# A change to a kernel

A Trainium2 kernel in Tile. Each change is traced through the code before it is run; then its result is given, and at the end why.

## The inputs

From the reference program:

~~~python
D_MODEL = 1024
BATCH = 1
SEQ = 1024
DEPTH = 1
N_HEADS = 8
N_KV_HEADS = 2
HEAD_DIM = 64
ATTN_WIDTH = N_HEADS * HEAD_DIM
KV_WIDTH = N_KV_HEADS * HEAD_DIM
WINDOW = 128
ATTN_BLOCK = 128
CONV_CH = 512
CONV_WIDTH = 31
Q_END = ATTN_WIDTH
K_END = Q_END + KV_WIDTH
V_END = K_END + KV_WIDTH
CONV_END = V_END + 2 * CONV_CH
IN_WIDTH = CONV_END + 2 * D_MODEL
N_EXPERTS = 32
TOP_K = 4
D_EXPERT = D_MODEL
SWIGLU_ALPHA = 1.702
SWIGLU_LIMIT = 7.0
MOE_BLOCK = 128
LN_EPS = 1e-5
DEEPNORM_ALPHA = (2 * DEPTH) ** 0.25
DEEPNORM_BETA = (8 * DEPTH) ** -0.25
kernel_name = "hybrid_swa_sink_conformer_moe_deepnorm"
_drawn_inputs = setup_inputs
def setup_inputs(seed: int = 0) -> dict:
    key = jax.random.key(seed)
    ks = jax.random.split(key, 24)
    def nrm(k, shape, scale):
        return jax.random.normal(k, shape, jnp.float32) * scale
    x = nrm(ks[0], (BATCH, SEQ, D_MODEL), 1.0)
    col_scale = jnp.ones((IN_WIDTH,), jnp.float32).at[K_END:V_END].set(DEEPNORM_BETA)
    w_in = nrm(ks[1], (DEPTH, D_MODEL, IN_WIDTH), D_MODEL ** -0.5) * col_scale
    b_in = nrm(ks[2], (DEPTH, IN_WIDTH), 0.02)
    attn_sinks = nrm(ks[3], (DEPTH, N_HEADS), 0.5)
    w_attn_br = nrm(ks[4], (DEPTH, ATTN_WIDTH, D_MODEL), ATTN_WIDTH ** -0.5 * DEEPNORM_BETA)
    conv_w = nrm(ks[5], (DEPTH, CONV_WIDTH, CONV_CH), CONV_WIDTH ** -0.5)
    conv_b = nrm(ks[6], (DEPTH, CONV_CH), 0.02)
    conv_ln_g = 1.0 + nrm(ks[7], (DEPTH, CONV_CH), 0.02)
    conv_ln_b = nrm(ks[8], (DEPTH, CONV_CH), 0.02)
    w_conv_br = nrm(ks[9], (DEPTH, CONV_CH, D_MODEL), CONV_CH ** -0.5 * DEEPNORM_BETA)
    b_conv_br = nrm(ks[10], (DEPTH, D_MODEL), 0.02)
    w_o = nrm(ks[11], (DEPTH, D_MODEL, D_MODEL), D_MODEL ** -0.5 * DEEPNORM_BETA)
    ln1_g = 1.0 + nrm(ks[12], (DEPTH, D_MODEL), 0.02)
    ln1_b = nrm(ks[13], (DEPTH, D_MODEL), 0.02)
    w_router = nrm(ks[14], (DEPTH, D_MODEL, N_EXPERTS), D_MODEL ** -0.5)
    b_router = nrm(ks[15], (DEPTH, N_EXPERTS), 0.01)
    w_up = nrm(ks[16], (DEPTH, N_EXPERTS, D_MODEL, 2 * D_EXPERT), D_MODEL ** -0.5)
    b_up = nrm(ks[17], (DEPTH, N_EXPERTS, 2 * D_EXPERT), 0.02)
    w_down = nrm(ks[18], (DEPTH, N_EXPERTS, D_EXPERT, D_MODEL), D_EXPERT ** -0.5 * DEEPNORM_BETA)
    b_down = nrm(ks[19], (DEPTH, N_EXPERTS, D_MODEL), 0.02)
    ln2_g = 1.0 + nrm(ks[20], (DEPTH, D_MODEL), 0.02)
    ln2_b = nrm(ks[21], (DEPTH, D_MODEL), 0.02)
    return {"x": x, "w_in": w_in, "b_in": b_in, "attn_sinks": attn_sinks, "w_attn_br": w_attn_br,
            "conv_w": conv_w, "conv_b": conv_b, "conv_ln_g": conv_ln_g, "conv_ln_b": conv_ln_b,
            "w_conv_br": w_conv_br, "b_conv_br": b_conv_br, "w_o": w_o, "ln1_g": ln1_g, "ln1_b": ln1_b,
            "w_router": w_router, "b_router": b_router, "w_up": w_up, "b_up": b_up,
            "w_down": w_down, "b_down": b_down, "ln2_g": ln2_g, "ln2_b": ln2_b}
def setup_inputs(seed=0):
    import zlib
    import numpy as np
    out = dict(_drawn_inputs(seed))
    spreads = {}
    factors = {'b_in': 5.049,
     'attn_sinks': 8.0,
     'conv_b': 5.464,
     'conv_ln_g': 7.29,
     'conv_ln_b': 8.0,
     'b_conv_br': 3.73,
     'b_router': 4.316,
     'b_up': 8.0,
     'b_down': 6.532,
     'ln2_g': 2.951,
     'ln2_b': 2.749}
    for name, (base, spread) in spreads.items():
        noise = np.random.default_rng([zlib.crc32(name.encode()), seed]).standard_normal(out[name].shape)
        drawn = base * np.exp(spread * noise) if base else spread * noise
        out[name] = jnp.asarray(drawn.astype(out[name].dtype))
    for name, factor in factors.items():
        out[name] = (out[name] * factor).astype(out[name].dtype)
    return out
~~~

## The kernel

This version passes the check below. Parts that the changes do not touch are left out, as marked.

~~~python
import math
from contextlib import ExitStack
import concourse.bass as bass
import concourse.tile as tile
from concourse import mybir
from concourse.masks import make_identity
from concourse._compat import with_exitstack
F32 = mybir.dt.float32
F32R = mybir.dt.float32r
BF16 = mybir.dt.bfloat16
I32 = mybir.dt.int32
U32 = mybir.dt.uint32
# ... lines 13 to 15 left out
PSUM = bass.MemoryType.PSUM
DRAM = bass.MemoryType.DRAM
P = 128
S = 1024
D = 1024
NB = 8
KC = 8
NE = 32
TOPK = 4
# ... lines 25 to 32 left out
SIGC = float(1.0 / (1.0 + math.exp(-SWA * LIM)))
NPX = 64
NSL = 24
COLS = 6
LNK = 0
SPL = (1, 0)
FIRST = 3
NORD = 7
MID = 16
T_AT, RT, LOG, SEL = (18, 22), 2, 6, 9
TQ = 9
TA, TB, TC, TD, TE = 0, 2, 3, 7, 2
AHEAD = 6
BROW, BC, ACTB, XG = 2, 3, 3, 3
V_AT, S_AT = (2, 3, 4, 5, 7), (0, 3)
CAPS = [320, 288, 256, 256, 256, 256, 192, 192, 192, 160, 160, 160, 160, 128, 128, 128,
        128, 128, 128, 96, 96, 96, 96, 96, 96, 64, 64, 64, 64, 64, 64, 64]
# ... lines 50 to 55 stand in the diff
                              ln1_b, w_router, b_router, w_up, b_up, w_down, b_down, ln2_g, ln2_b, out):
    nc = tc.nc
    x, w_in, b_in = x[0], w_in[0], b_in
    w_attn_br, w_conv_br, w_o = w_attn_br[0], w_conv_br[0], w_o[0]
    conv_w, w_router = conv_w[0], w_router[0]
    w_up, b_up, w_down, b_down = w_up[0], b_up[0], w_down[0], b_down[0]
    out = out[0]
    const = ctx.enter_context(tc.tile_pool(name="const", bufs=1))
    dram = ctx.enter_context(tc.tile_pool(name="dram", bufs=1, space=DRAM))
    ident = const.tile([P, P], F32, name="ident")
    make_identity(nc, ident)
    eps_t = const.tile([P, 1], F32, name="eps_t")
    nc.vector.memset(eps_t, EPS)
    hd = dram.tile([S + P, D], F32, name="hd")
    yd = dram.tile([S + P, D], F32, name="yd")
    bud = {w: dram.tile([NE, 2 * D], F32, name=f"bud{w}") for w in (P, 32)}
    xti = dram.tile([P, 2], I32, name="xti")
    tab = dram.tile([NE * TR, 2], F32, name="tab")
    def split(hi, lo, src):
        nc.scalar.activation(hi, src, AF.Copy)
        nc.vector.tensor_tensor(lo, src, hi.bitcast(F32), op=ALU.subtract)
# ... lines 77 to 80 left out
    def acc(name):
        return ps.tile([P, 512], F32, name=name, tag="acc", bufs=5)
    def trp(name):
        return ps.tile([P, 512], F32, name=name, tag="tr", bufs=3)
    class Expert:
        def __init__(self, pfx, cap, ev, idx, fast=True):
            self.pfx, self.cap, self.ev = pfx, cap, ev
            self.m, self.gi, self.si = idx
            full, rest = divmod(cap, P)
            self.blocks = [(P, i * P) for i in range(full)]
            c = full * P
            for w in (64, 32):
                if rest & w:
                    self.blocks.append((w, c))
                    c += w
            self.nb = len(self.blocks)
            self.split = fast and full > 0
            self.keep = any(w < P for w, c in self.blocks)
            self.raw, self.held, self.hi, self.lo, self.bias = {}, {}, {}, {}, {}
            self.xg, self.x = {}, {}
# ... lines 101 to 104 left out
        def t(self, tag, name, shape, dt=F32, bufs=2):
            return mo.tile(list(shape), dt, name=f"{self.pfx}{name}", tag=tag, bufs=bufs)
        def fetch(self, row=None):
            if row is None:
                row = self.ev(nc.gpsimd) * TR
            for i, (w, c) in enumerate(self.blocks):
                for g in range(P // w):
                    nc.gpsimd.dma_start(self.m[g * w:(g + 1) * w, i, :], tab[bass.ds(row + c, w), :])
        def indices(self):
            r = slice(0, self.nb)
            nc.vector.tensor_copy(self.gi[:, r], self.m[:, r, 0])
            for i, (w, c) in enumerate(self.blocks):
                if w < P:
                    nc.vector.tensor_scalar(self.si[:, i:i + 1], self.m[:, i, 0:1], float(P // w),
                                            (g32 if w == 32 else g64), op0=ALU.mult, op1=ALU.add)
        def gather(self, i):
            w = self.blocks[i][0]
            xg = self.xg[i] = self.t("xg", f"xg{i}", [P, D], bufs=XG)
            nc.gpsimd.indirect_dma_start(out=xg[:w, :], out_offset=None, in_=hd[:, :],
                                         in_offset=bass.IndirectOffsetOnAxis(ap=self.gi[:w, i:i + 1], axis=0))
        def x_T(self, i):
            w = self.blocks[i][0]
            if w == P and self.split:
                self.x[i] = tuple(self.t(f"x{a}{w}", f"x{a}{i}", [P, KC, w], F32R) for a in "hl")
            else:
                self.x[i] = (self.t(f"xh{w}", f"xr{i}", [P, KC, w]),)
            n = 4 if w == P else 8
            for k0 in range(0, KC, n):
                t = trp(f"{self.pfx}xt{i}{k0}")
                for k in range(n):
                    nc.tensor.transpose(t[:, k * w:(k + 1) * w], self.xg[i][:w, (k0 + k) * P:(k0 + k + 1) * P],
                                        ident[:w, :w])
                tv = t[:, :n * w].rearrange("p (k t) -> p k t", k=n)
                if len(self.x[i]) == 2:
                    split(self.x[i][0][:, k0:k0 + n, :], self.x[i][1][:, k0:k0 + n, :], tv)
                else:
                    nc.scalar.activation(self.x[i][0][:, k0:k0 + n, :], tv, AF.Copy)
        def load(self, s):
            ev = self.ev()
            self.raw[s], self.held[s] = [], []
            for h in range(2):
                raw = self.wslot(s, f"w{s}{h}")
                if s < 8:
                    v, k = s // 4, 2 * (s % 4) + h
                    src = w_up[bass.ds(ev, 1), k * P:(k + 1) * P, v * S:(v + 1) * S]
                else:
                    src = w_down[bass.ds(ev, 1), (s - 8) * 256:(s - 7) * 256, :].rearrange(
                        "e (p j) n -> p (e j) n", j=2)[:, h, :]
                nc.sync.dma_start(raw, src)
                self.raw[s].append(raw)
        def wslot(self, s, name, dt=F32):
# ... lines 156 to 159 left out
            self.held[s].append(i)
            return mo.tile([P, D], dt, name=f"{self.pfx}{name}", tag=f"W{i}", bufs=1)
        def split_w(self, s, h):
            if self.split:
# ... lines 164 to 166 left out
                if not self.keep:
                    wraw.add(self.held[s][0])
                    wfree.append(self.held[s].pop(0))
                self.hi.setdefault(s, []).append(hi)
                self.lo.setdefault(s, []).append(lo)
        def load_row(self, u):
            if any(w == P for w, c in self.blocks):
                row = self.brow[u] = self.t("brow", f"br{u}", [1, 512], bufs=BROW)
                nc.gpsimd.dma_start(row, bud[P][bass.ds(self.ev(nc.gpsimd), 1), u * 512:(u + 1) * 512])
        def load_bias(self, v):
            for i, (w, c) in enumerate(self.blocks):
                if w < P:
                    ng = P // w
                    bg = self.bias[v, i] = self.t(f"bg{w}", f"bg{i}{v}", [P, 8 * w])
                    src = bud[P if w == 64 else 32][bass.ds(self.ev(nc.gpsimd), 1), v * S:(v + 1) * S].rearrange(
                        "e (g n) -> e g n", g=ng)
                    for g in range(ng):
                        nc.gpsimd.dma_start(bg[g * w:(g + 1) * w], src[:, g].to_broadcast([w, 8 * w]))
        def bias_of(self, u):
            if u in self.brow:
                bc = self.t("bc", f"bc{u}", [P, 512], bufs=BC)
                nc.gpsimd.partition_broadcast(bc, self.brow.pop(u))
                for i, (w, c) in enumerate(self.blocks):
                    if w == P:
                        self.bias[u // 2, i, u % 2] = bc
        def mm(self, s, before=None):
            if s < 8 and s % 4 == 0 or s == 8:
                self.acc = [[acc(f"{self.pfx}{'d' if s == 8 else 'u'}{s}{i}{h}") for h in range(2 if w == P else 1)]
                            for i, (w, c) in enumerate(self.blocks)]
            raw, hi, lo = self.raw.pop(s), self.hi.pop(s, None), self.lo.pop(s, None)
            for i, (w, c) in enumerate(self.blocks):
                if before:
                    before(i)
                lhs = self.x[i] if s < 8 else self.aT[i]
                ng = P // w
                for kk in range(2):
                    k = 2 * (s % 4) + kk if s < 8 else 2 * (s - 8) + kk
                    st, sp = k == 0, k == KC - 1
                    if w == P and self.split:
                        terms = [(lhs[0], hi[kk]), (lhs[0], lo[kk]), (lhs[1], hi[kk])]
                    else:
                        terms = [(lhs[0], raw[kk])]
                    if w == P:
                        for h in range(2):
                            for j, (a, b) in enumerate(terms):
                                nc.tensor.matmul(self.acc[i][h], a[:, k, :], b[:, h * 512:(h + 1) * 512],
                                                 start=st and j == 0, stop=sp and j == len(terms) - 1)
                    else:
                        for j, (a, b) in enumerate(terms):
                            for g in range(ng):
                                if s < 8 and w == 32:
                                    rhs = b.rearrange("p (a f b t) -> p a b f t", a=2, b=2, t=2)[:, g // 2, g % 2]
                                else:
                                    rhs = b[:, g * 8 * w:(g + 1) * 8 * w]
                                nc.tensor.matmul(self.acc[i][0][g * w:(g + 1) * w, :8 * w], a[:, k, :], rhs,
                                                 start=st and j == 0, stop=sp and j == len(terms) - 1)
            wfree.extend(self.held.pop(s))
        def swiglu(self, v, i, h=0):
            w = self.blocks[i][0]
# ... lines 226 to 229 left out
            nc.vector.tensor_tensor(tt, self.acc[i][h][:, :n], self.bias[(v, i, h) if w == P else (v, i)], op=ALU.add)
            sg = self.t("sg", f"sg{v}{i}{h}", [P, n // 2])
            nc.scalar.activation(sg, tt[:, 0::2], AF.Sigmoid, scale=SWA)
            ln = tt[:, 1::2]
            nc.vector.tensor_scalar(ln, ln, 1.0 - LIM, 1.0 + LIM, op0=ALU.max, op1=ALU.min)
            nc.vector.scalar_tensor_tensor(ln, tt[:, 0::2], LIM, ln, op0=ALU.min, op1=ALU.mult)
            nc.vector.scalar_tensor_tensor(self.act[v, i][:, h * 256:h * 256 + n // 2], sg, SIGC, ln, op0=ALU.min,
                                           op1=ALU.mult)
        def swiglus(self, v):
            for i, (w, c) in enumerate(self.blocks):
                for h in range(2 if w == P else 1):
                    self.swiglu(v, i, h)
        def act_T(self, v, i):
            w = self.blocks[i][0]
            if v == 0:
                if w == P and self.split:
                    self.aT[i] = tuple(self.t(f"a{a}{w}", f"a{a}{i}", [P, KC, w], F32R) for a in "hl")
                else:
                    self.aT[i] = (self.t(f"ah{w}", f"ar{i}", [P, KC, w]),)
            t = trp(f"{self.pfx}aT{i}{v}")
            nq = w // 32
            k0 = 4 * v
            av = self.act[v, i].rearrange("p (g f j) -> p g j f", f=P, j=min(w // 32, 2))
            for q in range(nq):
                nc.tensor.transpose(t[:, q * P:(q + 1) * P], av[:, q // 2, q % 2, :] if w == P else av[:, 0, q, :],
                                    ident)
            if w == 64:
                tv = t[:, :2 * P].rearrange("p (j g t) -> p g j t", j=2, g=2)
                dst = [a[:, k0:k0 + 4, :].rearrange("p (g j) t -> p g j t", g=2) for a in self.aT[i]]
            else:
                tv = t[:, :nq * P].rearrange("p (k t) -> p k t", t=w)
                dst = [a[:, k0:k0 + 4, :] for a in self.aT[i]]
            if len(dst) == 2:
                split(dst[0], dst[1], tv)
            else:
                nc.scalar.activation(dst[0], tv, AF.Copy)
        def scale_out(self, i):
            w = self.blocks[i][0]
            n = D * w // P
            ys = self.ys[i] = self.t(f"ys{w}", f"ys{i}", [P, n])
            for h, a in enumerate(self.acc[i]):
                m = min(n, 512)
                nc.scalar.activation(ys[:, h * m:(h + 1) * m], a[:, :m], AF.Copy, scale=self.m[:, i, 1:2])
        def scatter(self):
            for i, (w, c) in enumerate(self.blocks):
                nc.gpsimd.indirect_dma_start(out=yd.rearrange("t (c d) -> (t c) d", c=P // w),
                                             out_offset=bass.IndirectOffsetOnAxis(
                                                 ap=(self.gi if w == P else self.si)[:, i:i + 1], axis=0),
                                             in_=self.ys.pop(i), in_offset=None, compute_op=ALU.add)
    with ExitStack() as dctx:
        dn = dctx.enter_context(tc.tile_pool(name="dn", bufs=1))
        wctx = ExitStack()
        wp = wctx.enter_context(tc.tile_pool(name="wp", bufs=2))
# ... lines 283 to 287 left out
            return ps.tile([P, 512], F32, name=name, tag="mm", bufs=3)
# ... lines 289 to 293 left out
        class Unit:
            def __init__(self, name, srcs, nk, y, post):
                self.name, self.srcs, self.nk, self.y, self.post_of = name, srcs, nk, y, post
            def load(self):
                self.raw = wp.tile([P, self.nk, P], F32, name="wraw" + self.name, tag="wraw", bufs=2)
                for dst, src in self.srcs:
                    nc.sync.dma_start(self.raw[dst], src)
# ... lines 301 to 304 left out
            def mm(self, h, hooks={}):
                t = mmps(f"{self.name}_{h}")
                yh, yl = self.y()
                for k in range(self.nk):
                    if k in hooks:
                        hooks[k]()
                    mm3(t, self.wh[:, k, :], self.wl[:, k, :], yh[k][:, halves[h]], yl[k][:, halves[h]], k == 0,
                        k == self.nk - 1)
                self.o = getattr(self, "o", []) + [t]
# ... lines 314 to 325 left out
        QM = dn.tile([P, KC, S], F32, name="qkv", tag="QM")
# ... lines 327 to 352 left out
        A, SG = [], {}
# ... lines 354 to 364 left out
        GT, M, GB = {}, [], {}
# ... lines 366 to 371 left out
        def post_ya(c):
            def post(h, sl, t):
                if not M:
                    M.append(dn.tile([P, KC, S], F32, name="merged", tag="QM"))
# ... lines 376 to 453 left out
        it = slot("C2", "it", shape=(96, tq, 2))
# ... lines 455 to 506 left out
        C = []
# ... lines 508 to 533 left out
        def scores(b, cs=(0, 2)):
            k0, W = keys(b)
# ... lines 536 to 553 left out
        def softmax(b):
            k0, W = keys(b)
# ... lines 556 to 563 left out
            for j in range(8):
                nc.scalar.activation(sc[j][:, :W], sc[j][:, :W], AF.Exp, bias=nm[:, j:j + 1],
                                     accum_out=dsum[:, j:j + 1])
            DS[b] = es, dsum
        def normalise(b):
            k0, W = keys(b)
# ... lines 570 to 681 left out
        todo = {30: [lambda: taps(8)], 31: [ln_sums], 32: [ln_center, ln_squares], 33: [ln_sumsq], 34: [ln_rstd],
# ... lines 683 to 725 left out
        M = M[0]
        wctx.close()
        wp = dctx.enter_context(tc.tile_pool(name="wp2", bufs=2, reuse_waits="tile"))
        rt = ctx.enter_context(tc.tile_pool(name="rt", bufs=1, side="right", reuse_waits="tile"))
        LG = []
        for i, ap in enumerate((ln1_g, ln1_b)):
            row = slot(f"C{i}", f"lrow{i}", shape=(1, D))
            nc.sync.dma_start(row, ap)
            bc = slot(f"A{i}", f"lbc{i}")
# ... lines 735 to 747 left out
        before = rt.tile([P, P], BF16, name="before")
        nc.gpsimd.memset(before, 1.0)
        nc.gpsimd.affine_select(before, before, pattern=[[1, P]], compare_op=ALU.is_gt, fill=0.0, base=0,
                                channel_multiplier=-1)
# ... lines 752 to 754 left out
               rt.tile([P, NE, 4], I32, name="si"))
# ... lines 756 to 770 left out
        nc.gpsimd.tensor_scalar(ida, ident, ALPHA, None, op0=ALU.mult)
# ... lines 772 to 783 left out
        MS, ST, RG, WO, YB, DST = {}, {}, {}, {}, {}, {}
# ... lines 785 to 798 left out
                ST[b] = wp.tile([P, 2, 6], F32, name=f"st{b}", tag="st")
            WO[b, h] = t
        def wo_post(b, h):
            sl = halves[h]
            nc.vector.scalar_tensor_tensor(HB[b][:, sl], HB[b][:, sl], ALPHA, WO[b, h], op0=ALU.mult, op1=ALU.add)
            nc.vector.bn_stats(ST[b][:, h, :], HB[b][:, sl])
        def ln1(b, mid=None):
            hb = HB[b]
            mv = wp.tile([P, 2], F32, name=f"mv{b}", tag="mv")
            nc.vector.bn_aggr(mv, ST[b])
            rstd = wp.tile([P, 1], F32, name=f"rstd{b}", tag="rstd")
            nc.scalar.activation(rstd, mv[:, 1:2], AF.Sqrt, bias=eps_t)
            if mid:
                mid()
            nc.vector.reciprocal(rstd, rstd)
            for sl in halves:
                nc.vector.scalar_tensor_tensor(hb[:, sl], hb[:, sl], mv[:, 0:1], LG[0][:, sl], op0=ALU.subtract, op1=ALU.mult)
                nc.vector.scalar_tensor_tensor(hb[:, sl], hb[:, sl], rstd, LG[1][:, sl], op0=ALU.mult, op1=ALU.add)
# ... lines 817 to 820 left out
        def route_T(b, is_=range(2)):
# ... lines 822 to 824 left out
            for i in is_:
                t = ps.tile([P, 512], F32, name=f"hTp{b}{i}", tag="s", bufs=2)
                for k in range(4):
                    nc.tensor.transpose(t[:, k * P:(k + 1) * P], HB[b][:, (4 * i + k) * P:(4 * i + k + 1) * P], ident)
                nc.scalar.activation(hT[:, 4 * i:4 * i + 4, :], t.rearrange("p (k t) -> p k t", k=4), AF.Copy)
        def route(b):
            hT = HT.pop(b)
            t = ps.tile([P, 512], F32, name=f"lgp{b}", tag="o", bufs=1)
            for k in range(KC):
                g = slice(k % 4 * NE, (k % 4 + 1) * NE)
# ... lines 835 to 838 left out
        def select(b):
            t, part = LGP.pop(b)
# ... lines 841 to 844 left out
            ng, ex, es = sm(b, "ng", [1]), sm(b, "ex", [TOPK]), sm(b, "esum", [1])
            nc.vector.max(top, lgt)
            nc.vector.tensor_scalar(ng, top[:, 0:1], -1.0, None, op0=ALU.mult)
            nc.scalar.activation(ex, top[:, :TOPK], AF.Exp, bias=ng, accum_out=es)
# ... lines 849 to 851 left out
            nc.vector.tensor_tensor(e4, iota0[:, None, :].to_broadcast([P, TOPK, NE]),
                                    tif[:, :, None].to_broadcast([P, TOPK, NE]), op=ALU.is_equal)
            nc.vector.tensor_reduce(mk, e4.rearrange("p k e -> p e k"), axis=AX.X, op=ALU.add)
# ... lines 855 to 857 left out
            else:
                (nc.vector if b < NB - 1 else nc.gpsimd).tensor_tensor(CM[:, b + 1, :], CM[:, b, :], mk, op=ALU.add)
            RG[b] = (e4, ex, es, tif)
        def rank(b):
            e4, ex, es, tif = RG[b]
# ... lines 863 to 866 left out
            nc.vector.reciprocal(es, es)
            nc.vector.tensor_scalar(REC[:, b, :, 1], ex, es, None, op0=ALU.mult)
            e4r, rk, dst = sm(b, "e4r", [TOPK, NE]), sm(b, "rk", [TOPK]), sm(b, "dst", [TOPK], I32)
            nc.vector.tensor_tensor(e4r, e4, t[:, None, :NE].to_broadcast([P, TOPK, NE]), op=ALU.mult)
            nc.vector.tensor_reduce(rk, e4r, axis=AX.X, op=ALU.add)
            nc.vector.scalar_tensor_tensor(dst, tif, float(TR), rk, op0=ALU.mult, op1=ALU.add)
            RG[b], DST[b] = e4, dst
        def place(b):
            for k in range(TOPK):
                nc.gpsimd.indirect_dma_start(out=tab[:, :], out_offset=bass.IndirectOffsetOnAxis(
                    ap=DST[b][:, k:k + 1], axis=0), in_=REC[:, b, k, :], in_offset=None)
        def weigh(b):
            e4 = RG[b]
            e4g, rg = sm(b, "e4g", [TOPK, NE]), sm(b, "rg", [3, NE], F32R)
            nc.vector.tensor_tensor(e4g, e4, REC[:, b, :, 1][:, :, None].to_broadcast([P, TOPK, NE]), op=ALU.mult)
            gt = sm(b, "gt", [NE])
            nc.vector.tensor_reduce(gt, e4g.rearrange("p k e -> p e k"), axis=AX.X, op=ALU.add)
            eng = nc.gpsimd if b < NB - 2 else nc.vector
            eng.tensor_copy(rg[:, 0:2, :], gt[:, None, :].to_broadcast([P, 2, NE]))
            eng.tensor_tensor(rg[:, 2, :], gt, rg[:, 0, :].bitcast(F32), op=ALU.subtract)
            RG[b] = rg
        def ranks_T(b):
            n = 3 * NE
            t = ps.tile([P, 512], F32, name=f"rgp{b}", tag="o", bufs=1)
            nc.tensor.transpose(t[:n, :P], RG[b].rearrange("p g e -> p (g e)").bitcast(F32), ident)
            nc.scalar.activation(RGT[:n, b, :], t[:n, :P], AF.Copy)
# ... lines 893 to 895 left out
        def y_init(b):
            yi = slot("O3" if b == NB - 1 else f"O{4 + b % 2}", f"yi{b}")
            for h, sl in enumerate(halves):
                nc.vector.scalar_tensor_tensor(yi[:, sl], HB[b][:, sl], ALPHA, YB[b, h], op0=ALU.mult, op1=ALU.add)
            (nc.sync if b < NB - 3 else nc.scalar).dma_start(yd[b * P:(b + 1) * P, :], yi)
        def y_ps(b, tag):
            for h, sl in enumerate(halves):
# ... lines 903 to 905 left out
        def y_out(b):
            yi = slot(f"O{4 + b % 2}", f"yi{b}")
            for h, sl in enumerate(halves):
                nc.scalar.activation(yi[:, sl], YB[b, h], AF.Copy)
            nc.scalar.dma_start(yd[b * P:(b + 1) * P, :], yi)
# ... lines 911 to 917 left out
        def order():
            t = OR["t"]
            krow, kcol, cmp = small("krow", [NE, NE]), small("kcol", [NE, 1]), small("cmp", [NE, NE])
            nc.vector.scalar_tensor_tensor(krow, t[:NE, 0:NE], float(NE), rev[:NE], op0=ALU.mult, op1=ALU.add)
            nc.vector.scalar_tensor_tensor(kcol, t[:NE, NE:NE + 1], float(NE), rcol, op0=ALU.mult, op1=ALU.add)
            nc.vector.tensor_scalar(cmp, krow, kcol, None, op0=ALU.is_gt)
            erank = OR["rank"] = small("erank", [NE, 1])
            nc.vector.tensor_reduce(erank, cmp, axis=AX.X, op=ALU.add)
# ... lines 926 to 928 left out
        nc.gpsimd.tensor_scalar(rcol, prt[:NE], -1.0, float(NE - 1), op0=ALU.mult, op1=ALU.add)
        bcol = small("bcol", [NE, 2, P])
        nc.gpsimd.tensor_copy(bcol[:, 1, :], prt[:NE].to_broadcast([NE, P]))
        gated = [0]
        def expert_of(j):
            ev = {}
            def value(eng=None):
                key = gated[0], eng
                if key not in ev:
                    src = (ids, ids2)[gated[0]]
                    ev[key] = (eng or nc.sync).value_load(src[0:1, j:j + 1], min_val=0, max_val=NE - 1)
                return ev[key]
            return Expert(f"p{j}", CAPS[j], value, [t[:, j] for t in IDX])
        ex = [expert_of(j) for pair in PAIRS for j in pair]
        wo_load(2)
        wo_split(0)
        for b in range(NB):
            last = b == NB - 1
            if 1 <= b < NB - 2:
                wo_load(b + 2)
            wo_mm(b, 0, dict(zip(T_AT, (lambda: route_T(b - 1, (0,)), lambda: route_T(b - 1, (1,))))) if b else {})
            wo_post(b, 0)
            if b == 1:
                nc.scalar.activation(bd[:3 * NE], bdr[:3 * NE], AF.Copy)
                nc.gpsimd.tensor_tensor(bd[NE:2 * NE], bdr[NE:2 * NE], bd[NE:2 * NE].bitcast(F32), op=ALU.subtract)
            if not last:
                wo_split(b + 1)
            sel = {RT: lambda: ranks_T(b - 2) if b > 1 else None, LOG: lambda: route(b - 1), SEL: lambda: select(b - 1)} if b else {}
            if not last:
# ... lines 958 to 969 left out
        b = NB - 1
# ... lines 971 to 982 left out
        nc.scalar.activation(ids, t[0:1, 64:64 + NE], AF.Copy)
# ... lines 984 to 992 left out
        weigh(b)
        ranks_T(b)
        y_mm(b, 0)
        y_mm(b, 1)
        y_init(b)
        for e in ex[:2]:
            e.fetch()
            e.indices()
        t = ps.tile([P, 512], F32, name="ccol_ps", tag="o", bufs=1)
        ccol = small("ccol", [NE, 1])
        nc.tensor.matmul(t[:NE, 0:1], CM[:, NB, :], onesb[:, 0:1], start=True, stop=True)
        nc.vector.tensor_copy(ccol, t[:NE, 0:1])
    mctx = ExitStack()
    mo = mctx.enter_context(tc.tile_pool(name="mo", bufs=2, reuse_waits="tile"))
    ps = ctx.enter_context(tc.tile_pool(name="mps", bufs=2, space=PSUM, reuse_waits="tile"))
    wfree, wraw = list(range(NSL)), set()
# ... lines 1009 to 1015 stand in the diff
        nsplit = 0
        def fits(g):
            free, q, nl = len(wfree) - 2, nsplit, nloaded + 1
            if free < 0:
                return False
            for t in range(g + 1, total):
                while t >= 0 and q < min(2 * t + AHEAD, 2 * total):
                    if q // 2 >= nl:
                        return free >= 2
                    e = G[q // 2][0]
                    if e.split:
                        free -= 2
                        if free < 0:
                            return False
                        free += not e.keep
                    q += 1
                if t >= 0:
                    e = G[t][0]
                    free += (6 if e.keep else 4) if e.split else 2
            return True
        def split_ahead(g, n=AHEAD):
            nonlocal nsplit
            while nsplit < min(2 * g + n, 2 * total):
                t = nsplit // 2
                G[t][0].split_w(G[t][1], nsplit % 2)
                nsplit += 1
        def load_ahead(g):
            nonlocal nloaded
            while nloaded < total and fits(g):
                G[nloaded][0].load(G[nloaded][1])
                nloaded += 1
        def overflow():
            t = trp("scnt_ps")
# ... lines 1049 to 1051 left out
            nc.vector.tensor_tensor(over, t[:, 0:NE], capr, op=ALU.subtract)
# ... lines 1053 to 1055 left out
            for m in range(1, S // P):
                nc.vector.scalar_tensor_tensor(nx, over, float(m * P), nx, op0=ALU.is_gt, op1=ALU.add)
# ... lines 1058 to 1060 left out
                nc.vector.tensor_tensor(cum2[:, d:], cum[:, d:], cum[:, :NE - d], op=ALU.add)
                cum, cum2 = cum2, cum
            nc.vector.tensor_copy(nxi, cum[0:1, NE - 1:NE])
            xcol = small("xcol", [P, 3])
            nc.vector.tensor_scalar(cum2, cum, prt, None, op0=ALU.is_le)
            nc.vector.tensor_reduce(xcol[:, 1:2], cum2, axis=AX.X, op=ALU.add)
            nc.vector.tensor_tensor(cum, cum, nx, op=ALU.subtract)
            nc.vector.scalar_tensor_tensor(cum, cum, -float(P), capr, op0=ALU.mult, op1=ALU.add)
            nc.vector.tensor_scalar(nx, iota0, xcol[:, 1:2], None, op0=ALU.is_equal)
            nc.vector.tensor_tensor(idr, idr, nx, op=ALU.mult)
            nc.vector.tensor_reduce(xcol[:, 0:1], idr, axis=AX.X, op=ALU.add)
            nc.vector.tensor_tensor(cum, cum, nx, op=ALU.mult)
            nc.vector.tensor_reduce(xcol[:, 2:3], cum, axis=AX.X, op=ALU.add)
            nc.vector.scalar_tensor_tensor(xcol[:, 2:3], prt, float(P), xcol[:, 2:3], op0=ALU.mult, op1=ALU.add)
            nc.vector.scalar_tensor_tensor(xcol[:, 1:2], xcol[:, 0:1], float(TR), xcol[:, 2:3], op0=ALU.mult, op1=ALU.add)
            nc.vector.tensor_scalar(xcol[:, 1:2], xcol[:, 1:2], float(NE * TR - P), None, op0=ALU.min)
# ... lines 1077 to 1085 stand in the diff
        g0 = {e.pfx: pos[e.pfx, 0] for e in ex}
        tpos = [g0[e.pfx] - 2 - e.nb + i for e, i in blocks]
        for n, e in enumerate(ex):
            p = g0[e.pfx] - 4 * (n % 2)
            if n > 1:
                at(p - 16, e.fetch)
                at(p - 13, e.indices)
            for v in range(2):
                q = pos[e.pfx, 4 * v]
                at(q - 4, e.load_bias, v)
                at(q - 4, e.load_row, 2 * v)
                at(q - 3, e.load_row, 2 * v + 1)
                at(q, e.bias_of, 2 * v)
                at(q + 1, e.bias_of, 2 * v + 1)
                at(q + 3, e.swiglus, v)
# ... lines 1101 to 1108 stand in the diff
                at(max(tpos[n - XG], f - 12), e.gather, i)
        for n, (e, i) in enumerate(blocks):
            if e is not ex[0]:
                at(tpos[n], e.x_T, i)
        def behind(g):
            for f, a in sorted(todo.pop(g, ()), key=lambda fa: rank_of.index(fa[0].__name__)):
                f(*a)
        for g in range(FIRST):
            G[g][0].load(G[g][1])
            nloaded += 1
        for e, i in blocks[:XG]:
            e.gather(i)
        nc.gpsimd.tensor_copy(ids2, ids)
        gated[0] = 1
        load_ahead(-3)
        split_ahead(0, 1)
        e = ex[0]
        e.x_T(0)
        split_ahead(-1)
        for g in sorted(g for g in todo if g < 0):
            behind(g)
        nc.vector.tensor_copy(bcol[:, 0, :], ccol[0:NE].to_broadcast([NE, P]))
        for g, (e, s) in enumerate(G):
            split_ahead(g)
            e.mm(s, (lambda i: e.x_T(i) if i else None) if g == 0 else None)
            if g == 200:
# ... lines 1135 to 1196 stand in the diff
_OUTS = [((1, S, D), 'float32')]
def kernel(**inputs):
    import numpy as _np
    import concourse.bacc as _bacc
    import concourse.tile as _tile
    from concourse import mybir as _mybir
    from concourse.bass_utils import run_bass_kernel_spmd as _run
    nc = _bacc.Bacc("TRN2", target_bir_lowering=False, num_devices=1)
    arrays, args = {}, []
    for name in _INS:
        a = _np.ascontiguousarray(inputs[name])
        arrays[f"in_{name}_dram"] = a
        args.append(nc.dram_tensor(f"in_{name}_dram", a.shape, _mybir.dt.from_np(a.dtype), kind="ExternalInput").ap())
    for i, (shape, dtype) in enumerate(_OUTS):
        dt = _mybir.dt.from_np(_np.dtype(dtype))
        args.append(nc.dram_tensor(f"out_{i}_dram", shape, dt, kind="ExternalOutput").ap())
# ... lines 1213 to 1216 left out
~~~

## The check

Each version is built for the chip and then run in the instruction-level simulator with its race detector on. The run must end, and the outputs must be finite and agree with the reference within bounds. A version can fail by a data race, a semaphore race, a deadlock, NaN or inf, wrong values, a read of memory that it has not written, or a refusal by the build. The simulator fills memory that was never written with NaN and refuses most reads of bytes that still belong to an earlier tile. Tile gives a tile its slot at its first write; tiles of one tag take their slots in the order in which the code first writes them, while other ready work may be reordered; a deadlock over slots is found when the kernel is built. The race detector takes semaphore waits and drains, with what follows from them, as order. Queue order serves between TensorE's matmuls and transposes, except in the row-tile case below; on another engine it does not order a compute instruction's write after an earlier compute instruction's read, whatever the distance. It also counts as data races, when nothing orders them, two engines on one PSUM bank and 32-partition quadrant, reads included; two matmuls from different row tiles of one tiling mode into one bank and quadrant; and two Pool instructions in which different Q7 cores both read or both write the same 16 partitions, the cores being counted from each operand's start partition. A wait on an engine's compute instruction covers its earlier compute instructions. Most reads of SBUF or PSUM bytes last written under another tensor's name are refused, padding included.

## Change 1, to the kernel above

~~~diff
--- before.py
+++ after.py
@@ -50,6 +50,7 @@
 PAIRS = [(6, 31), (1, 30), (13, 19), (2, 29), (9, 14), (7, 20), (21, 22), (0, 28), (15, 23), (3, 27), (10, 16), (8, 24),
          (11, 17), (4, 26), (12, 18), (5, 25)]
 TR = 9 * P
+FDVE = (0, 4)
 @with_exitstack
 def kernel_body(ctx: ExitStack, tc: tile.TileContext, x, w_in, b_in, attn_sinks, w_attn_br,
                               conv_w, conv_b, conv_ln_g, conv_ln_b, w_conv_br, b_conv_br, w_o, ln1_g,
@@ -1009,7 +1010,8 @@
     with tc.manual_schedule():
         NS = 12
         pairs = [(ex[n], ex[n + 1]) for n in range(0, NE, 2)]
-        G = [(e, 4 * ph + s) for pair in pairs for ph in range(3) for e in pair for s in range(4)]
+        G = [(e, 4 * ph + s) for pair in pairs[:-1] for ph in range(3) for e in pair for s in range(4)]
+        G += [(e, s) for e in pairs[-1] for s in range(NS)]
         total = len(G)
         pos = {(e.pfx, s): g for g, (e, s) in enumerate(G)}
         nloaded = 0
@@ -1077,9 +1079,83 @@
             xci = small("xci", [P, 2], I32)
             nc.vector.tensor_copy(xci, xcol[:, 0:2])
             nc.sync.dma_start(xti[:, :], xci)
+        last = ex[-1]
+        assert [w for w, c in last.blocks] == [64]
+        FY, F = {}, {}
+        HALVES = (slice(0, 512), slice(512, 1024))
+        in_halves = lambda ap: ap.rearrange("t (c d) -> (t c) d", c=2)
+        def fin_const():
+            for i, ap in enumerate((ln2_g, ln2_b)):
+                t = F["w", i] = mo.tile([P, D], F32, name=f"l2w{i}", tag="xg", bufs=XG)
+                nc.gpsimd.dma_start(t, ap.to_broadcast([P, D]))
+            for i, ap in enumerate((ln2_g, ln2_b)):
+                t = F["h", i] = mo.tile([P, 512], F32, name=f"l2h{i}", tag="bc", bufs=BC)
+                for h, sl in enumerate(HALVES):
+                    nc.gpsimd.dma_start(t[h * 64:(h + 1) * 64], ap[:, sl].to_broadcast([64, 512]))
+            av, df = (mo.tile([P, P], F32, name=n, tag=n, bufs=1) for n in ("f_av", "f_df"))
+            for h in range(2):
+                nc.vector.tensor_tensor(av[:, h * 64:(h + 1) * 64], ident[:, 0:64], ident[:, 64:128], op=ALU.add)
+            nc.vector.tensor_scalar(av, av, 0.5, None, op0=ALU.mult)
+            nc.vector.tensor_tensor(df, ident, av, op=ALU.subtract)
+            F["av"], F["df"] = av, df
+            F["s"] = mo.tile([P, 4, NB], F32, name="f_s", tag="f_s", bufs=1)
+        def fin_gather():
+            F["y"] = mo.tile([P, 512], F32, name="yg", tag="ys64", bufs=2)
+            nc.gpsimd.indirect_dma_start(out=F["y"], out_offset=None, in_=in_halves(yd),
+                                         in_offset=bass.IndirectOffsetOnAxis(ap=last.si[:, 0:1], axis=0))
+        def fin_load(b, tag, pfx="fy"):
+            FY[b] = mo.tile([P, D], F32, name=f"{pfx}{b}", tag=tag, bufs=1 if tag[0] == "W" else 2)
+            nc.gpsimd.dma_start(FY[b], yd[b * P:(b + 1) * P, :])
+        def fin_stats(b, dve=False):
+            y, s = FY[b], F["s"][:, :, b:b + 1]
+            if dve:
+                st = mo.tile([P, 2, 6], F32, name=f"fst{b}", tag="fst")
+                for h, sl in enumerate(HALVES):
+                    nc.vector.bn_stats(st[:, h, :], y[:, sl])
+                mv = mo.tile([P, 2], F32, name=f"fmv{b}", tag="fmv")
+                nc.vector.bn_aggr(mv, st)
+                nc.vector.tensor_scalar(s[:, 1], mv[:, 0:1], -1.0, None, op0=ALU.mult)
+                nc.vector.tensor_scalar(s[:, 2], mv[:, 1:2], float(D), None, op0=ALU.mult)
+            else:
+                for i, f in enumerate((AF.Copy, AF.Square)):
+                    o = mo.tile([P, D], F32, name=f"fo{b}{i}", tag="ys128")
+                    if i == 0:
+                        nc.scalar.activation(o, y, AF.Copy, accum_out=s[:, 0])
+                        nc.scalar.activation(s[:, 1], s[:, 0], AF.Copy, scale=-1.0 / D)
+                    else:
+                        nc.scalar.activation(o, y, AF.Square, bias=s[:, 1], accum_out=s[:, 2])
+            nc.vector.scalar_tensor_tensor(y, y, s[:, 1], F["w", 0], op0=ALU.add, op1=ALU.mult)
+        def fin_out(*bs):
+            s = F["s"][:, :, bs[0]:bs[-1] + 1]
+            nc.scalar.activation(s[:, 3], s[:, 2], AF.Sqrt, bias=eps_t, scale=1.0 / D)
+            nc.vector.reciprocal(s[:, 3], s[:, 3])
+            for b in bs:
+                y = FY.pop(b)
+                nc.vector.scalar_tensor_tensor(y, y, F["s"][:, 3, b:b + 1], F["w", 1], op0=ALU.mult, op1=ALU.add)
+                nc.sync.dma_start(out[b * P:(b + 1) * P, :], y)
+        def fin_slots():
+            y = F["y"]
+            nc.vector.scalar_tensor_tensor(y, last.acc[0][0], last.m[:, 0, 1:2], y, op0=ALU.mult, op1=ALU.add)
+            st = mo.tile([P, 6], F32, name="fsts", tag="fst")
+            nc.vector.bn_stats(st, y)
+            mv = mo.tile([P, 2], F32, name="fmvs", tag="fmv")
+            nc.vector.bn_aggr(mv, st)
+            t = trp("fsp")
+            nc.tensor.matmul(t[:, 0:2], F["av"], mv, start=True, stop=True)
+            nc.tensor.matmul(t[:, 2:3], F["df"], mv[:, 0:1], start=True, stop=True)
+            s = mo.tile([P, 4], F32, name="fss", tag="fss", bufs=1)
+            nc.vector.tensor_copy(s[:, 0:3], t[:, 0:3])
+            nc.vector.scalar_tensor_tensor(s[:, 3:4], s[:, 2:3], s[:, 2:3], s[:, 1:2], op0=ALU.mult, op1=ALU.add)
+            nc.scalar.activation(s[:, 3:4], s[:, 3:4], AF.Sqrt, bias=eps_t)
+            nc.vector.scalar_tensor_tensor(y, y, s[:, 0:1], F["h", 0], op0=ALU.subtract, op1=ALU.mult)
+            nc.vector.reciprocal(s[:, 3:4], s[:, 3:4])
+            nc.vector.scalar_tensor_tensor(y, y, s[:, 3:4], F["h", 1], op0=ALU.mult, op1=ALU.add)
+        def fin_scatter():
+            nc.gpsimd.indirect_dma_start(out=in_halves(out), out_offset=bass.IndirectOffsetOnAxis(
+                ap=last.si[:, 0:1], axis=0), in_=F["y"], in_offset=None, bounds_check=2 * S - 1, oob_is_err=False)
         todo = {}
         rank_of = ("x_T", "swiglus", "act_T", "scale_out", "bias_of", "scatter", "fetch", "indices", "gather", "load_row",
-                   "load_bias")
+                   "load_bias", "fin_const", "fin_gather", "fin_load", "fin_stats", "fin_out")
         def at(g, f, *a):
             todo.setdefault(g, []).append((f, a))
         blocks = [(e, i) for e in ex for i in range(e.nb)]
@@ -1101,8 +1177,19 @@
             for i in range(e.nb):
                 at(pos[e.pfx, 4 + i], e.act_T, 0, i)
                 at(pos[e.pfx, 8 + (i > 0)], e.act_T, 1, i)
-                at(pos[e.pfx, 11], e.scale_out, i)
-            at(pos[e.pfx, 11] + 2, e.scatter)
+                if e is not last:
+                    at(pos[e.pfx, 11], e.scale_out, i)
+            if e is not last:
+                at(pos[e.pfx, 11] + (0 if e is ex[-2] else 2), e.scatter)
+        q = pos[last.pfx, 0]
+        at(q - 3, fin_const)
+        at(q, fin_gather)
+        for b in range(NB):
+            at(q, fin_load, b, ("xh128", "xl128", "ah128", "al128")[b // 2])
+        for s, b in zip((4, 5, 6, 7, 8, 9, 10, 11), range(NB)):
+            at(q + s, fin_stats, b, b in FDVE)
+        for s, bs in ((7, (0, 1)), (8, (2, 3)), (9, (4, 5)), (11, (6, 7))):
+            at(q + s, fin_out, *bs)
         for n, (e, i) in enumerate(blocks):
             if n >= XG:
                 f = g0[e.pfx] // 24 * 24
@@ -1135,62 +1222,40 @@
                 overflow()
             load_ahead(g)
             behind(g)
-        for g in sorted(todo):
-            behind(g)
+        assert not todo
+        fin_slots()
+        fin_scatter()
+        last.scale_out(0)
     nxv = nc.values_load(nxi[0:1, 0:1], min_val=0, max_val=NPX)
-    with tc.For_i(0, nxv, 1) as it:
-        xe = mo.tile([1, 2], I32, name="xe", tag="xe")
-        nc.sync.dma_start(xe, xti[bass.ds(it, 1), :])
-        ev = {n: n.value_load(xe[0:1, 0:1], min_val=0, max_val=NE - 1) for n in (nc.sync, nc.gpsimd)}
-        row = nc.gpsimd.value_load(xe[0:1, 1:2], min_val=0, max_val=NE * TR - P)
-        idx = [mo.tile([P, 4, 2], F32, name="xm", tag="xm"), mo.tile([P, 4], I32, name="xgi", tag="xgi"), None]
-        e = Expert("x", P, lambda eng=nc.sync: ev[eng], idx, fast=False)
-        e.fetch(row)
-        e.indices()
-        e.gather(0)
-        e.x_T(0)
-        for s in range(12):
-            e.load(s)
-            e.mm(s)
-            if s in (3, 7):
-                for u in (s // 2 - 1, s // 2):
-                    e.load_row(u)
-                    e.bias_of(u)
-                e.swiglus(s // 4)
-                e.act_T(s // 4, 0)
-        e.scale_out(0)
-        e.scatter()
+    with tc.If(nxv > 0):
+        last.scatter()
+        with tc.For_i(0, nxv, 1) as it:
+            xe = mo.tile([1, 2], I32, name="xe", tag="xe")
+            nc.sync.dma_start(xe, xti[bass.ds(it, 1), :])
+            ev = {n: n.value_load(xe[0:1, 0:1], min_val=0, max_val=NE - 1) for n in (nc.sync, nc.gpsimd)}
+            row = nc.gpsimd.value_load(xe[0:1, 1:2], min_val=0, max_val=NE * TR - P)
+            idx = [mo.tile([P, 4, 2], F32, name="xm", tag="xm"), mo.tile([P, 4], I32, name="xgi", tag="xgi"), None]
+            e = Expert("x", P, lambda eng=nc.sync: ev[eng], idx, fast=False)
+            e.fetch(row)
+            e.indices()
+            e.gather(0)
+            e.x_T(0)
+            for s in range(12):
+                e.load(s)
+                e.mm(s)
+                if s in (3, 7):
+                    for u in (s // 2 - 1, s // 2):
+                        e.load_row(u)
+                        e.bias_of(u)
+                    e.swiglus(s // 4)
+                    e.act_T(s // 4, 0)
+            e.scale_out(0)
+            e.scatter()
+        for b in range(NB):
+            fin_load(b, f"W{b}", "ry")
+            fin_stats(b, True)
+            fin_out(b)
     mctx.close()
-    fin = ctx.enter_context(tc.tile_pool(name="fin", bufs=2, reuse_waits="tile"))
-    FY, LG2 = [], []
-    for b in range(NB):
-        FY.append(fin.tile([P, D], F32, name=f"fy{b}", tag="fy", bufs=8))
-        nc.sync.dma_start(FY[b], yd[b * P:(b + 1) * P, :])
-        if b < 2:
-            row = fin.tile([1, D], F32, name=f"l2row{b}", tag=f"l2row{b}", bufs=1)
-            nc.scalar.dma_start(row, (ln2_g, ln2_b)[b])
-            bc = fin.tile([P, D], F32, name=f"l2bc{b}", tag=f"l2bc{b}", bufs=1)
-            nc.gpsimd.partition_broadcast(bc, row)
-            LG2.append(bc)
-    for b in range(NB):
-        y = FY[b]
-        mv = fin.tile([P, 2], F32, name=f"fmv{b}", tag="fmv")
-        st = fin.tile([P, 2, 6], F32, name=f"fst{b}", tag="fst")
-        for h in range(2):
-            nc.vector.bn_stats(st[:, h, :], y[:, h * 512:(h + 1) * 512])
-        nc.vector.bn_aggr(mv, st)
-        rstd = fin.tile([P, 1], F32, name=f"frs{b}", tag="frs")
-        nc.scalar.activation(rstd, mv[:, 1:2], AF.Sqrt, bias=eps_t)
-        nc.vector.reciprocal(rstd, rstd)
-        for c in range(2) if b >= NB - 2 else (None,):
-            cs = slice(None) if c is None else slice(c * 512, (c + 1) * 512)
-            nc.vector.scalar_tensor_tensor(y[:, cs], y[:, cs], mv[:, 0:1], LG2[0][:, cs], op0=ALU.subtract, op1=ALU.mult)
-            if b == NB - 1 or c == 1:
-                nc.vector.scalar_tensor_tensor(y[:, cs], y[:, cs], rstd, LG2[1][:, cs], op0=ALU.mult, op1=ALU.add)
-            else:
-                nc.scalar.activation(y[:, cs], y[:, cs], AF.Copy, scale=rstd)
-                nc.gpsimd.tensor_tensor(y[:, cs], y[:, cs], LG2[1][:, cs], op=ALU.add)
-            (nc.scalar if b % 2 else nc.sync).dma_start(out[b * P:(b + 1) * P, cs], y[:, cs])
 _INS = ['x', 'w_in', 'b_in', 'attn_sinks', 'w_attn_br', 'conv_w', 'conv_b', 'conv_ln_g', 'conv_ln_b', 'w_conv_br',
         'b_conv_br', 'w_o', 'ln1_g', 'ln1_b', 'w_router', 'b_router', 'w_up', 'b_up', 'w_down', 'b_down', 'ln2_g',
         'ln2_b']
~~~

### Trace

**1. Hunks.**
- `FDVE = (0, 4)` is a constant.
- `G`: the last pair now runs one expert after the other instead of in three phases.
- New `fin_*` functions use tags `xg`, `bc`, `ys64`, `ys128`, `xh128`/`xl128`/`ah128`/`al128`, `W0`–`W7`, `fst`, `fmv`, `fss`, `f_av`, `f_df`, `f_s`, one `tr` bank, and DRAM `yd` and `out`.
- `rank_of` gains five names.
- The schedule drops `scale_out` and `scatter` for `last`, moves the scatter of `ex[-2]`, and adds `fin_*` entries.
- The tail asserts `not todo` and adds `fin_slots`, `fin_scatter`, `last.scale_out(0)`.
- The overflow loop moves inside `tc.If(nxv > 0)`, with a recompute of all blocks; the `fin` pool goes.

**2. The assertion.** `PAIRS` ends in `(5, 25)`. Counting `CAPS`, index 5 is 256, indices 19–24 are 96 and 25–31 are 64. So `ex[-2]` has two 128 blocks, and `last` has `blocks == [(64, 0)]`. The assertion holds.

**3. Step order.** `total` is 15·24 + 24 = 384. `pos` of `ex[-2]` starts at 360 and of `last` at 372.
- `ex[-2]`: swiglus at 363 and 367, `act_T` v=0 at 364 and 365, v=1 at 368 and 369. `mm` 8 at 368 reads k 0–1, and k 4–5 is first read at 370, after both transposes.
- `last`: gather no later than the `x_T` at 369, swiglus at 375 and 379, `act_T` at 376 and 380, `mm` 10 at 382. Each precedes its reader.
- `fetch` for `last` is at 368−16 = 352 and `indices` at 355, both before `gather`.

Every key is at most 383, so `assert not todo` holds.

**4. PSUM tag `acc`, five banks.** `ex[-2]` takes four at 360. `swiglus(0)` at 363 reads them before 364 takes four more; 367 does the same for 368. `last` takes one at 372 while four still belong to `scale_out` of 371, which is already issued. Four plus one is five, with no cycle.

**5. Weight slots.** Could `fits` fail on the new order? It walks `G` itself, counting `free += 2` for an unsplit expert and 6 or 4 for a split one. Nothing in it assumes pairs. `split_w` internals are partly left out, but they are keyed by `s`.

**6. Tag `xg`, three slots.** The order of first writes is block 0 and block 1 of `ex[-2]`, `last`, `l2w0`, `l2w1`. At 369 `x_T` ranks before `fin_const`, and the blocks of `ex[-2]` were transposed at 356 and 357. Thus two slots are free. In the overflow loop one `xg` is needed while `l2w0/1` stay live, and `last`'s slot serves.

**7. Tag `bc`, three slots.** `l2h0/1` follow the four biases of `ex[-2]`, last read at 367. The loop needs two at once; `F["h"]` has its last read in `fin_slots`, so both are released by then.

**8. The FY slots.** `fin_load` uses four tags with two buffers each, [P, 1024] fp32, as many bytes as [P, KC, 128]. Their last readers are the matmuls of 367 for x and 371 for a, all issued before the loads of 372. `last` uses `xh64` and `ah64`, so it never competes. `ry` tiles take `W0`–`W7`, one buffer each, after the loop.

**9. Is `yd` complete when read?** Rank order at 371 is `scale_out`, then `scatter`. Every other scatter is earlier. `fin_gather` and `fin_load` at 372 read `yd`, a pool tile, so the tracked dependency makes them wait for the scatter's completion. The Trainium skill page on DMA says queue order would not suffice; here the wait is on the access history. Apart from what the overflow loop adds, only the contribution of `last` is missing, and `fin_slots` adds that.

**10. Statistics.** For `b` = 1: `s[:, 0]` is the sum, `s[:, 1]` is −mean, and `Square` with that bias accumulates D·var in `s[:, 2]`. For `b` = 0: −mean and var·1024. Then `(y + s1) * g`, the root of `s2/D + eps`, its reciprocal, and `y * r + b`. Both agree with a layer norm. Pairs: (0,1) written at 376/377, used at 379; (4,5) at 380/381, used at 381, where `fin_stats` ranks first; (6,7) at 382/383, used at 383. No unwritten column is read, since `s[:, 0]` of blocks 0 and 4 has no reader.

**11. `fin_slots`.** Partition p holds half p//64 of slot p%64, as `rhs = b[:, g*512:...]` and `si = 2*idx + g64` show. `av[p, m]` is 0.5 where p%64 = m%64, which is symmetric, so `t[:, 0:2]` is the averaged mean and variance, and `df` gives the deviation d. Variance is the average plus d², as coded. The second `start=True` in the bank clears bits, not data, by the PSUM page of the Trainium skill, so columns 0:2 survive. The accumulate reads one PSUM operand, `acc`, with SBUF `y` and an SBUF scalar, which is legal on the Vector engine. `l2h` halves match the partition halves.

**12. Two readers of `acc[0][0]`.** Vector reads it in `fin_slots`, Scalar in `last.scale_out(0)`. These are two engines on one bank; Tile serialises same-bank pairs within a tensor, so they are ordered.

**13. Padding slots.** Indices of empty slots should lie at or above S; the scatter into `out` drops entries beyond `2 * S - 1`. The gather reads the spare `yd` rows. Their initialisation is in left-out lines, but the accumulating scatters already read those rows.

**14. Writes to `out`.** `fin_out` writes rows through SP, then `fin_scatter` overwrites some through Pool, and the `If` body writes again. Is that write after write ordered? `out` is a kernel argument and not a pool tile. No line shows an explicit wait; the order rests on Tile tracking accesses to that tensor. Tile is described as tracking write-after-write through access history and supplying all semaphores; whether a plain DRAM argument counts is not spelled out. This remains open.

**15. The `If`.** `last.scatter` pops `ys[0]`, written by `scale_out(0)` just before; it shares tag `ys64` with `F["y"]`, two buffers, both fitting. In the recompute all of `yd` is reloaded, so every row of `out` is right, including those of `last`.

**16. Space.** New bytes are about 1.4 KiB per partition; the `fin` pool of over 40 KiB disappears, though at another time. The total cannot be formed.

**17. Weighing.** Arithmetic, slots, banks and step order agree. The riskiest new access is `fin_scatter` into `out` after the `fin_out` stores, closed only by Tile's write-after-write tracking; failing that, a data race would be met first. The forecast is a pass.

Verdict before the run: it passes the check (chance of passing: 69 in 100).

### Result

The version read memory that it had not written, or went out of bounds.

~~~text
RuntimeError: Attempt to read data for sbuf tensor gi_3628 (id: 338) accessed memory that's uninitialized
~~~

## Trying a fix

The message names SBUF tensor `gi_3628`, likely the index tile behind `self.gi`, read before it is written. In the new `G`, `last` has `g0` 372. The unchanged `p = g0[e.pfx] - 4 * (n % 2)` gives 368, so `e.fetch` falls at 352 and `e.indices` at 355. Its gather uses `f = g0[e.pfx] // 24 * 24`, which is 360. Three blocks back stands the one block of expert 18, with `tpos` 337, so `max(337, 348)` puts `e.gather` at 348, before `indices` writes `gi`. The line `G += [(e, s) for e in pairs[-1] for s in range(NS)]` set this off: under the old order `p` was 360 and `indices` came at 347. A repair has to count both from one base. Moving `p` to the start of the pair restores the old lead and leaves the `xg` order alone.

~~~diff
--- before.py
+++ after.py
@@ -1163,5 +1163,5 @@
         tpos = [g0[e.pfx] - 2 - e.nb + i for e, i in blocks]
         for n, e in enumerate(ex):
-            p = g0[e.pfx] - 4 * (n % 2)
+            p = g0[e.pfx] // 24 * 24
             if n > 1:
                 at(p - 16, e.fetch)
~~~

For `last`, `fetch` moves to 344 and `indices` to 347, one step before its gather at 348. Every other expert starts at 24k or 24k + 4, so its `p` stays as it was. No tile, slot or byte is added, and each expert has its own index columns. The remaining risk is a fault hidden so far in the new tail, above all the order of `fin_scatter` after the stores to `out`, or the recompute in the `If`. A pass is likelier than not. Chance of passing: 77 in 100.

The patched version passed the check.

The run confirms that the message is gone and that no second fault showed; the patched version was not run on a chip. The patch cures the fault and gives up no part of the change. "A repair has to count both from one base" is too strict: with `indices` at 355, placing the gather of `last` anywhere from 355 to 368 would also serve. That `gi_3628` is `self.gi` rests on a left-out line.

## Why change 1 failed

The rule is write before read: an expert's index column has to be written before its gather takes row numbers from it. It comes from the code's issue order and the message. Tile orders a read after writes that come earlier in the code, and cannot make it wait for one that comes later.

Before the change the interleaved order kept both experts of a pair within four steps of the pair's start, so the two formulas gave the same base.

A chip would be harmed (not run): the gather would take row numbers from whatever lay in SBUF, and the later write cannot serve it.

The trace in hindsight. Step 3 went wrong. It says "gather no later than the `x_T` at 369" and then "both before `gather`". 369 is the `tpos` of `last`, where `x_T` runs; it bounds the gather from above only. The gather's own place, `at(max(tpos[n - XG], f - 12), e.gather, i)`, was never worked out, though the line and `f = g0[e.pfx] // 24 * 24` are printed.

The assumption was that both formulas move with `g0`. One subtracts a fixed 4 for odd `n`; the other rounds down to a multiple of 24. They agree for 364 and part for 372.

Step 6 gives the right order of `xg` tiles but also never asks when `last` is gathered. Step 17 repeats the error of step 3 where it says that "step order" agrees. The doubt left open in step 14 concerns lines that the patched version keeps; it passed the race detector with them.

To carry over. When a change moves an item in a schedule, recompute the step of each of its producers and consumers from their own formulas: a fixed offset and a rounding to the group may agree only for the old position.
